# A change to a kernel

A Trainium2 kernel in raw Bass. Each change is traced through the code before it is run; then its result is given, and at the end why.

## The inputs

From the reference program:

~~~python
D_MODEL = 1024
BATCH = 1
SEQ = 512
DEPTH = 2
CHUNK = 64
N_MEM = 256
SB_HEADS = 8
SB_HEAD_DIM = 64
SB_WIDTH = SB_HEADS * SB_HEAD_DIM
SB_BLOCK = 128
CV_WIDTH = D_MODEL // 2
CV_KERNEL = 31
SC_WIDTH = D_MODEL // 2
SC_KERNEL = 3
N_BRANCH = 3
OFF_SB = 0
OFF_CV = OFF_SB + 3 * SB_WIDTH
OFF_SC = OFF_CV + 2 * CV_WIDTH
OFF_GATE = OFF_SC + 3 * SC_WIDTH
IN_WIDTH = OFF_GATE + N_BRANCH * D_MODEL
XA_HEADS = 4
XA_HEAD_DIM = D_MODEL // XA_HEADS
PEER_HEADS = 8
N_KEYS = 128
N_EXPERTS = N_KEYS * N_KEYS
PEER_KEY_DIM = 128
PEER_TOPK = 16
PEER_BLOCK = 128
kernel_name = "hybrid_sb_conformer_shortconv_peer_block"
_drawn_inputs = setup_inputs
def setup_inputs(seed: int = 0) -> dict:
    key = jax.random.key(seed)
    ks = jax.random.split(key, 24)
    f32 = jnp.float32
    nrm = lambda k, shape, s: jax.random.normal(k, shape, f32) * s
    gain = lambda k, shape: 1.0 + 0.01 * jax.random.normal(k, shape, f32)
    L, D = DEPTH, D_MODEL
    return {
        "x": jax.random.normal(ks[0], (BATCH, SEQ, D), f32),
        "mem": jax.random.normal(ks[1], (BATCH, N_MEM, D), f32),
        "norm_mix_g": gain(ks[2], (L, D)),
        "w_in": nrm(ks[3], (L, D, IN_WIDTH), D ** -0.5),
        "conv_dw_w": nrm(ks[4], (L, CV_KERNEL, CV_WIDTH), CV_KERNEL ** -0.5),
        "conv_dw_b": nrm(ks[5], (L, CV_WIDTH), 0.01),
        "conv_ln_g": gain(ks[6], (L, CV_WIDTH)),
        "conv_ln_b": nrm(ks[7], (L, CV_WIDTH), 0.01),
        "sc_w": nrm(ks[8], (L, SC_KERNEL, SC_WIDTH), SC_KERNEL ** -0.5),
        "w_branch": nrm(ks[9], (L, N_BRANCH, SB_WIDTH, D), SB_WIDTH ** -0.5),
        "b_gate": nrm(ks[10], (L, N_BRANCH * D), 0.01),
        "w_out": nrm(ks[11], (L, D, D), D ** -0.5),
        "norm_xa_g": gain(ks[12], (L, D)),
        "norm_mem_g": gain(ks[13], (L, D)),
        "xa_wq": nrm(ks[14], (L, D, D), D ** -0.5),
        "xa_wkv": nrm(ks[15], (L, D, 2 * D), D ** -0.5),
        "xa_wo": nrm(ks[16], (L, D, D), D ** -0.5),
        "norm_ffn_g": gain(ks[17], (L, D)),
        "peer_wq": nrm(ks[18], (L, D, PEER_HEADS * 2 * PEER_KEY_DIM), D ** -0.5),
        "peer_keys": nrm(ks[19], (L, PEER_HEADS, 2, N_KEYS, PEER_KEY_DIM), PEER_KEY_DIM ** -0.5),
        "peer_u": nrm(ks[20], (L, N_EXPERTS, D), D ** -0.5),
        "peer_v": nrm(ks[21], (L, N_EXPERTS, D), PEER_HEADS ** -0.5),
        "final_g": gain(ks[22], (D,)),
    }
def setup_inputs(seed=0):
    import zlib
    import numpy as np
    out = dict(_drawn_inputs(seed))
    spreads = {}
    factors = {'conv_ln_g': 3.082,
     'conv_ln_b': 3.306,
     'b_gate': 3.616,
     'norm_xa_g': 5.547,
     'norm_mem_g': 4.755,
     'final_g': 31.926,
     'norm_ffn_g': 3.615}
    for name, (base, spread) in spreads.items():
        noise = np.random.default_rng([zlib.crc32(name.encode()), seed]).standard_normal(out[name].shape)
        drawn = base * np.exp(spread * noise) if base else spread * noise
        out[name] = __import__('jax').numpy.asarray(drawn.astype(out[name].dtype))
    for name, factor in factors.items():
        out[name] = (out[name] * factor).astype(out[name].dtype)
    return out
~~~

## The kernel

This version passes the check below. Parts that the changes do not touch are left out, as marked.

~~~python
from contextlib import ExitStack
import concourse.bass as bass
from concourse import mybir
P = 128
T = 512
D = 1024
KC = D // P
LAYERS = 2
TB = T // P
N_MEM = 256
MB = N_MEM // P
SB_TILES = 4
# ... lines 13 to 17 left out
PH = 8
LISTS = 2 * PH
NK = 128
TOPK = 16
SEL = PH * TOPK
NEG = -3.0e38
# ... lines 24 to 29 left out
GT = P
DT = T - GT
DB = DT // P
FRONT = 12 + 8 + 12
BACK = 8 + 16 + 8 + 8 + 16
GATES = 3 * KC
PAIRS = NK // 2
FIRST = FRONT // 4 + KC + BACK // 4
GROUPS = P // 16
HALVES = 2 * GROUPS
LEAD = 10
# ... lines 41 to 47 stand in the diff
SELS = (SEL - SEL_EARLY) // (PAIRS // STEPS)
assert SEL_EARLY % GB == 0 and SELS % GB == 0
USES = FIRST + 4 * PAIRS // 4
G1 = FRONT // 4 + KC
ROUNDED = [KC - 1 + 8 + USES - FIRST] * 3 + [8 + USES - FIRST]
STREAM = 4 * PAIRS
HROWS = 16
ROUNDS = 2 * KC
F32 = mybir.dt.float32
F32R = mybir.dt.float32r
BF16 = mybir.dt.bfloat16
# ... lines 59 to 61 left out
AX = mybir.AxisListType
ZW = [T - P * sb for sb in range(TB)]
ZO = [0, 512, 1024, 896]
ZCOLS = sum(ZW)
CONSTS = ("ident", "ones", "negones", "tri", "iota", "negmask", "iota16")
def build_trunk(nc, xT, memT, par_d, const_d, front_d, gates_d, branch_d, back_d, keys_d, expert_d, up_rows, down_rows, outT):
    gate_d = nc.dram_tensor("gate_table", (DB * GROUPS, P, NK, 16), F32, kind="Internal").ap()
    early_d = nc.dram_tensor("early_gelu", (2 * EARLY, P, DT), F32, kind="Internal").ap()
    ctx = ExitStack()
    with ctx:
        def sem(name):
            return ctx.enter_context(nc.semaphore(name))
        top = [(nc.sbuf_base + 63) // 64 * 64]
        def region(size):
            at = top[0]
            top[0] += (size + 31) // 32 * 32
            return at
        def place(name, at, shape, dt):
            return nc.alloc_sbuf_tensor_at(name, [P] + list(shape), dt, offset=at)
# ... lines 81 to 84 left out
        WHI, WLO = region(RING * 4), region(RING * 4)
        whi = place("whi", WHI, [RING], F32R)
        wlo = place("wlo", WLO, [RING], F32R)
        TAIL = 4 * 1024 * 4
        early = (place("early0", RAW + TAIL, [DT], F32), place("early1", WHI + TAIL, [DT], F32))
        selT = place("selT", WLO + TAIL, [3, P], F32)
        h = place("h", region(KC * T * 4), [KC, T], F32)
        XHI, XLO = region(KC * T * 4), region(KC * T * 4)
        xhi = place("xhi", XHI, [KC, T], F32R)
        xlo = place("xlo", XLO, [KC, T], F32R)
        xtok = place("xtok", XHI, [KC, T], F32)[:, :, 0:GT]
        acc = place("acc", XLO, [KC, T], F32)[:, :, 0:GT]
        E = region(24 * T * 4)
        bhi = place("bhi", E, [12, T], F32R)
        blo = place("blo", E + 12 * T * 4, [12, T], F32R)
        sp = place("sp", E + 4 * T * 4, [ZCOLS], F32)
        soft = place("soft", E + 16 * T * 4, [ZCOLS], F32)
        mhi = place("mhi", E + 8192, [KC, N_MEM], F32R)
        mlo = place("mlo", E + 16384, [KC, N_MEM], F32R)
        xvT = place("xvT", E + 24576, [KC, N_MEM], F32)
        xkT = place("xkT", E + 32768, [KC, N_MEM], F32)
        xv = place("xv", E + 40960, [MB, D], F32)
        ohi = place("ohi", E, [KC, T], F32R)
        olo = place("olo", E + 16384, [KC, T], F32R)
# ... lines 109 to 113 left out
        vtok = place("vtok", F + 24576, [TB, T], F32)
# ... lines 115 to 117 left out
        mghi = place("mghi", F, [KC, T], F32R)
        mglo = place("mglo", F + 16384, [KC, T], F32R)
        xqT = place("xqT", F, [KC, T], F32)
        prob = place("prob", F + 16384, [2, TB * N_MEM], F32)
        probT = place("probT", F + 24576, [MB, T], F32)
        gbuf = place("gbuf", E, [2, NK, 16], F32)
        cand = place("cand", E + 16384, [PH, TOPK * TOPK], F32)
        onehot2 = place("onehot2", E + 24576, [HROWS, NK], F32)
        gtile = place("gtile", E, [2, DB * GROUPS, QUAD, 16], F32)
        act_e = place("act_e", E + 24576, [2, 2, DT], F32)
        accd = place("accd", E, [DB, D], F32)
        ubuf = place("ubuf", E + 32768, [GB, KC, GT], F32)
        vbuf = place("vbuf", E + 49152, [GB, KC, GT], F32)
        keys = place("keys", E + 65536, [LISTS, NK], F32)
        gidx = place("gidx", E + 65536, [SEL], U32)
# ... lines 133 to 139 stand in the diff
        vals = place("vals", E + 65536 + 8192, [TB, LISTS, TOPK], F32)
        inds = place("inds", E + 65536 + 12288, [TB, LISTS, TOPK], U32)
        eh = place("eh", E + 65536 + 4096, [2, 2, DT], F32R)
        el = place("el", E + 65536 + 4096 + 2 * 2 * DT * 4, [2, 2, DT], F32R)
        const = place("const", region(6 * 512 + 64), [6 * P + TOPK], F32)
        identb = place("identb", region(256), [P], BF16)
        negmaskb = place("negmaskb", region(256), [P], BF16)
        par = place("par", region(PAR_COLS * 4), [PAR_COLS], F32)
        std = place("std", region(T * 4), [T], F32)
        SQ = region(4 * T * 4)
        sq = place("sq", SQ, [2, T], F32)
        xf = place("xf", SQ + 2 * T * 4, [2, T], F32)
        sg = place("sg", SQ, [3, T], F32)
        pqT = place("pqT", SQ, [2, T], F32)
        rest = place("rest", SQ + 2 * T * 4, [TB, NK], F32)
        UP = region(SB_TILES * (T + 30) * 4 + (T + 2) * 4)
# ... lines 156 to 162 stand in the diff
        ps = ctx.enter_context(nc.psum_tensor("ps", [P, 8, T], F32))
        def acc_bank(tb, half):
            return 2 + 2 * tb + half
        def dot_col(e):
            return small[:, 8 + e % GB:9 + e % GB]
        def gelu_col(e):
            return small[:, 12 + e % GB:13 + e % GB]
        def coef_col(e):
            return small[:, 16 + e % GB:17 + e % GB]
        base_col = small[:, 60:61]
        OUT_BANK = (0, 1, 2, 4, 6, 3, 5, 0)
        def cst(name, w=P):
            k = CONSTS.index(name) * P
            return const[:, k:k + w]
# ... lines 177 to 179 left out
        loaded = [sem(f"loaded{s}") for s in range(4)]
        rounded = [sem(f"rounded{s}") for s in range(4)]
        split = [sem(f"split{s}") for s in range(4)]
        used = [sem(f"used{s}") for s in range(4)]
        x_loaded, par_loaded, const_loaded, mem_loaded, keys_loaded = (
            sem(n) for n in ("x_loaded", "par_loaded", "const_loaded", "mem_loaded", "keys_loaded"))
        consts_ready = sem("consts_ready")
        sq_ready, sq_used, std_ready, xf_ready, xhi_ready, xlo_ready = (
            sem(n) for n in ("sq_ready", "sq_used", "std_ready", "xf_ready", "xhi_ready", "xlo_ready"))
        h_ready = sem("h_ready")
        qkv_copied, vt_done, vt_copied = sem("qkv_copied"), sem("vt_done"), sem("vt_copied")
        z_done, ln_ready, sp_ready, c_done, a_ready, y_done = (
            sem(n) for n in ("z_done", "ln_ready", "sp_ready", "c_done", "a_ready", "y_done"))
        yhi_ready, ylo_ready = sem("yhi_ready"), sem("ylo_ready")
        cv_sig, cv_u, conv_ready = sem("cv_sig"), sem("cv_u"), sem("conv_ready")
        mu_done, dev_ready, dsq_ready, var_done, ln_std, ln_scaled, chi_ready, clo_ready = (
            sem(n) for n in ("mu_done", "dev_ready", "dsq_ready", "var_done", "ln_std", "ln_scaled", "chi_ready", "clo_ready"))
        sc_copied, sc_cx, sc_y, shi_ready, slo_ready = (
            sem(n) for n in ("sc_copied", "sc_cx", "sc_y", "shi_ready", "slo_ready"))
        gate_sig, br_done, br_used, mlo_ready = (sem(n) for n in ("gate_sig", "br_done", "br_used", "mlo_ready"))
        kv_copied, xvt_done, xvt_copied, xq_copied = (sem(n) for n in ("kv_copied", "xvt_done", "xvt_copied", "xq_copied"))
        xs_done, xs_neg, xs_exp, xs_norm, xt_done, xt_copied, xo_done, xohi_ready, xolo_ready = (
            sem(n) for n in ("xs_done", "xs_neg", "xs_exp", "xs_norm", "xt_done", "xt_copied", "xo_done", "xohi_ready", "xolo_ready"))
# ... lines 203 to 208 stand in the diff
        early_stored = [sem(f"early_stored{s}") for s in range(2)]
        w_ready, eh_ready, el_ready = (sem(n) for n in ("w_ready", "eh_ready", "el_ready"))
        gt_loaded = [sem(f"gt_loaded{k}") for k in range(2)]
        act_loaded = [sem(f"act_loaded{k}") for k in range(2)]
        xt_turned, xtok_hi, gidx_ready = sem("xt_turned"), sem("xtok_hi"), sem("gidx_ready")
        u_loaded = [sem(f"u_loaded{k}") for k in range(GB)]
        v_loaded = [sem(f"v_loaded{k}") for k in range(GB)]
        dot_done, coef_ready, axpy_done = sem("dot_done"), sem("coef_ready"), sem("axpy_done")
        down_done, acc_out, acc_out2, acc_turned, h_final = (sem(n) for n in ("down_done", "acc_out", "acc_out2", "acc_turned", "h_final"))
        out_ready, out_stored = sem("out_ready"), sem("out_stored")
# ... lines 219 to 222 left out
        def _(sp_):
# ... lines 224 to 226 left out
            def feed(s, L, use, row, src, width=1024):
                at = eng.snap(row)
                n = eng.snap(L * USES + use)
                eng.wait_ge(split[s], n)
                eng.dma_start(raw[:, SLOT[s]:SLOT[s] + width], src[at]).then_inc(loaded[s], 16)
# ... lines 232 to 285 left out
        def _(pool):
# ... lines 287 to 295 left out
            def low(s, L, count):
                a, b = SLOT[s], SLOT[s] + 1024
                pool.wait_ge(rounded[s], L * ROUNDED[s] + count)
                eng.tensor_tensor(wlo[:, a:b], raw[:, a:b], whi[:, a:b].bitcast(F32), ALU.subtract).then_inc(split[s], 1)
# ... lines 300 to 337 left out
        def _(act):
            A = nc.scalar.activation
# ... lines 340 to 357 left out
            def load_gates(j, q):
                at = act.snap(j * (2 * STEPS) + QUAD * q)
                act.dma_start(gtile[:, q % 2, :, :, :], gate_d[:, :, bass.ds(at, QUAD), :].rearrange("h p a t -> p h a t")).then_inc(gt_loaded[q % 2], 16)
            def load_acts(j, r):
                at = act.snap(j * (2 * STEPS) + 2 * r)
# ... lines 363 to 365 left out
            with act.Fori(0, LAYERS) as L:
# ... lines 367 to 447 left out
                def xs_exps(hd):
                    act.wait_ge(xs_neg, L * XA_HEADS + hd + 1)
                    for tb in range(TB):
                        a = 8 + 4 * (hd % 2) + tb
                        A(prob[:, hd % 2, tb * N_MEM:(tb + 1) * N_MEM],
                          ps[:, tb // 2, (tb % 2) * N_MEM:(tb % 2 + 1) * N_MEM],
                          ACT.Exp, bias=small[:, a:a + 1], accum_out=small[:, a + 8:a + 9]).then_inc(xs_exp, 1)
                def xt_copies(hd):
                    act.wait_ge(xo_done, L * (XA_HEADS * 2) + hd * 2)
                    for m in range(MB):
                        act.wait_ge(xt_done, L * (XA_HEADS * MB) + hd * MB + m + 1)
                        A(probT[:, m, :], ps[:, 4 + m, :], ACT.Copy).then_inc(xt_copied, 1)
                def xo_copies(hd):
                    for c in range(2):
                        act.wait_ge(xo_done, L * (XA_HEADS * 2) + hd * 2 + c + 1)
                        A(ohi[:, 2 * hd + c, :], ps[:, 6 + c, :], ACT.Copy).then_inc(xohi_ready, 1)
# ... lines 464 to 481 left out
                xo_copies(2)
                xt_copies(3)
                xo_copies(3)
                act.wait_ge(h_ready, (L + 1) * ROUNDS)
                norm(L, 3, lambda c: h[:, c, :], T, xhi)
                for l in range(LISTS):
                    panel(l % 4, L, base + 8 + l // 4)
                    if l >= 2:
                        act.wait_ge(score_done, L * LISTS + l - 1)
                    A(pqT[:, l % 2, :], ps[:, l % 4, :], ACT.Copy).then_inc(pq_copied, 1)
                    round_panel(l % 4, L, base + 8 + l // 4 + 1)
                act.wait_ge(xt_turned, L * 2 + 1)
                A(xtok, ps[:, 0:2, :].rearrange("p a (b n) -> p (a b) n", n=GT), ACT.Copy).then_inc(xtok_hi, 1)
                def early_pair(i):
                    for m in range(2):
                        n = 2 * i + m
                        panel(n % 4, L, FIRST + n // 4)
                        act.wait_ge(early_stored[m], (L * EARLY + i) * 16)
                        A(early[m][:, :], ps[:, 5 + m, 0:DT], ACT.Gelu).then_inc(early_ready[m], 1)
# ... lines 501 to 507 stand in the diff
                def row_copies(b, k):
                    y = b * GROUPS + k // 2
                    if k % 2 == 0:
                        act.wait_ge(g_stored[y % 2], (L * (DB * GROUPS // 2) + y // 2) * 16)
# ... lines 512 to 517 stand in the diff
                    act.drain()
                    at = act.snap(j * SELS + (L * 0 + e))
# ... lines 520 to 535 stand in the diff
                    if b + 1 < DB:
                        pick_turn(b + 2)
                    else:
                        for s in range(2):
                            act.wait_ge(g_stored[s], (L + 1) * (DB * GROUPS // 2 * 16))
                        act.nop(nofuse=True)
                        load_gates(L * 0, 0)
                        load_gates(L * 0, 1)
                        load_acts(L * 0, 0)
                        load_acts(L * 0, 1)
                    early_pair(i + HALVES + 1)
                def steps(j, first, last):
                    e = SEL_EARLY
                    for r in range(STEPS):
                        for m in range(2):
                            s = 2 * (r % 2) + m
                            if not (first and r < 2):
                                panel(s, L, j * (STEPS // 2) + (FIRST + PAIRS // 2 + r // 2 - 1))
                                round_panel(s, L, j * (STEPS // 2) + (FIRST + PAIRS // 2 + r // 2))
                        act.wait_ge(w_ready, L * PAIRS + j * STEPS + (r + 1))
                        A(eh[:, r % 2, :, :], weighted[:, :, :], ACT.Copy).then_inc(eh_ready, 1)
                        if first and r == 2:
                            for m in range(2):
                                act.wait_ge(early_stored[m], (L + 1) * (EARLY * 16))
                            act.nop(nofuse=True)
# ... lines 561 to 564 left out
                        while e < SEL_EARLY + SELS * (r + 1) // STEPS:
                            coef(e, j)
                            e += 1
                steps(L * 0, True, False)
                with act.Fori(1, PAIRS // STEPS - 1) as j:
                    steps(j, False, False)
                steps(L * 0 + (PAIRS // STEPS - 1), False, True)
                for half in range(2):
                    for tb in range(2):
                        act.wait_ge(down_done, L * (2 * DB - 1) + half * DB + tb + 1)
                        A(accd[:, tb, half * T:(half + 1) * T], ps[:, acc_bank(tb, half), :], ACT.Copy).then_inc(acc_out, 1)
            norm(LAYERS, 0, lambda c: h[:, c, :], T, None, LAYERS * KC)
        @block.vector
        def _(dve):
            V = nc.vector
            TT, TS, STT = V.tensor_tensor, V.tensor_scalar, V.scalar_tensor_tensor
# ... lines 581 to 583 left out
            def low(n):
                s = n % 4
                a = SLOT[s]
                dve.wait_ge(rounded[s], L * ROUNDED[s] + ((KC - 1 if s < 3 else 0) + 8 + n // 4 + 1))
                TT(wlo[:, a:a + 1024], raw[:, a:a + 1024], whi[:, a:a + 1024].bitcast(F32), ALU.subtract).then_inc(split[s], 1)
# ... lines 589 to 591 left out
            def norm(L, k, src, w, g, lo, hi):
# ... lines 593 to 595 left out
                def low(c):
                    dve.wait_ge(xhi_ready, L * NORMS + k * KC + c + 1)
                    TT(lo[:, c, :], xf[:, c % 2, 0:w], hi[:, c, :].bitcast(F32), ALU.subtract).then_inc(xlo_ready, 1)
# ... lines 599 to 616 left out
            with dve.Fori(0, LAYERS) as L:
# ... lines 618 to 626 left out
                def taps(ct, lo, hi):
                    for k in range(lo, hi):
                        drain()
                        w = pc("cw", ct * CV_TAPS + k)
                        if k == 0:
                            ins = TS(conv[:, ct, :], upad[:, ct, 0:T], w, pc("cb", ct), ALU.mult, ALU.add)
                        else:
                            ins = STT(out=conv[:, ct, :], in0=upad[:, ct, k:k + T], scalar=w, in1=conv[:, ct, :], op0=ALU.mult, op1=ALU.add)
# ... lines 635 to 686 left out
                def merge(dt, order, last):
# ... lines 688 to 698 left out
                    V.tensor_copy(mghi[:, dt, :], sg[:, 0, :])
                    drain()
                    TT(mglo[:, dt, :], sg[:, 0, :], mghi[:, dt, :].bitcast(F32), ALU.subtract).then_inc(mlo_ready, 1)
# ... lines 702 to 705 left out
                def residual(use, part=range(KC)):
                    for i in part:
                        panel(i % 4, L, use + i // 4)
                        TT(h[:, i, :], h[:, i, :], ps[:, i % 4, :], ALU.add).then_inc(h_ready, 1)
# ... lines 710 to 715 left out
                def softmax(hd):
                    a = 8 + 4 * (hd % 2)
                    dve.wait_ge(xs_done, L * XA_HEADS + hd + 1)
                    V.tensor_reduce(small[:, a + 16:a + 20], ps[:, 0:2, :].rearrange("p a (b m) -> p (a b) m", b=2), AX.X, ALU.max)
                    drain()
                    TS(small[:, a:a + 4], small[:, a + 16:a + 20], -1.0, None, ALU.mult).then_inc(xs_neg, 1)
                    dve.wait_ge(xs_exp, (L * XA_HEADS + hd + 1) * TB)
                    V.reciprocal(small[:, a + 24:a + 28], small[:, a + 8:a + 12])
                    drain()
                    for tb in range(TB):
                        TS(prob[:, hd % 2, tb * N_MEM:(tb + 1) * N_MEM], prob[:, hd % 2, tb * N_MEM:(tb + 1) * N_MEM],
                           small[:, a + 24 + tb:a + 25 + tb], None, ALU.mult).then_inc(xs_norm, 1)
                for hd in range(XA_HEADS + 1):
                    if hd < XA_HEADS:
                        softmax(hd)
                    if hd:
                        for c in range(2 * hd - 2, 2 * hd):
                            dve.wait_ge(xohi_ready, L * KC + c + 1)
# ... lines 734 to 739 stand in the diff
                    for tb in range(TB):
                        V.max(vals[:, tb, l, 0:8], scores[tb])
                    drain()
                    for tb in range(TB):
                        V.match_replace(rest[:, tb, :], vals[:, tb, l, 0:8], scores[tb], NEG)
                    for tb in range(TB):
                        V.max_index(inds[:, tb, l, 0:8], vals[:, tb, l, 0:8], scores[tb]).then_inc(score_used, 1)
                    drain()
                    for tb in range(TB):
                        V.max(vals[:, tb, l, 8:16], rest[:, tb, :])
                    drain()
                    for tb in range(TB):
                        V.max_index(inds[:, tb, l, 8:16], vals[:, tb, l, 8:16], rest[:, tb, :])
# ... lines 753 to 803 stand in the diff
                                           op0=ALU.mult, op1=ALU.add, accum_out=dot_col(e)).then_inc(dot_done, 1)
                def axpy(e):
# ... lines 806 to 856 stand in the diff
                            drain()
                    if b + 1 < DB:
                        drain()
                        pick_gaps(b + 2)
                    for m in range(2):
                        low(2 * (i + HALVES) + m)
                    if b + 1 < DB:
                        pick_shares(b + 2, eidx[:, 2, :]).then_inc(pick_ready, 1)
                    for m in range(2):
                        low(2 * (i + HALVES + 1) + m)
                def by_group(x):
                    return x.rearrange("p m (h t) -> p m h t", t=16)
                e = SEL_EARLY
                for r in range(PAIRS):
                    k, q = r % 2, r // 4 % 2
                    drain()
                    dve.wait_ge(act_loaded[k], (L * (PAIRS // 2) + r // 2 + 1) * 16)
                    dve.wait_ge(gt_loaded[q], (L * (PAIRS // 8) + r // 8 + 1) * 16)
                    TT(by_group(weighted[:, :, :]), by_group(act_e[:, k, :, :]),
                       gtile[:, q, :, 2 * (r % 4):2 * (r % 4) + 2, :].rearrange("p h m t -> p m h t"), ALU.mult).then_inc(w_ready, 1)
                    first = e
                    while e < SEL_EARLY + (SEL - SEL_EARLY) * (r + 1) // PAIRS:
                        dot(e)
                        e += 1
                    low(2 * PAIRS + 2 * r)
                    dve.wait_ge(eh_ready, L * PAIRS + r + 1)
                    TT(el[:, k, :, :], weighted[:, :, :], eh[:, k, :, :].bitcast(F32), ALU.subtract).then_inc(el_ready, 1)
                    low(2 * PAIRS + 2 * r + 1)
                    for n in range(first - 1, e - 1):
                        axpy(n)
                        if n + 2 < e:
                            drain()
                drain()
                axpy(SEL - 1)
                for half in range(2):
                    if half:
                        panel(3, L, USES - 1)
                    else:
                        dve.wait_ge(down_done, L * (2 * DB - 1) + 3)
                    V.tensor_copy(accd[:, 2, half * T:(half + 1) * T], ps[:, acc_bank(2, half), :]).then_inc(acc_out2, 1)
                for c in range(KC):
                    dve.wait_ge(acc_turned, L * KC + c + 1)
                    TT(h[:, c, :], h[:, c, :], ps[:, OUT_BANK[c], :], ALU.add).then_inc(h_final, 1)
            dve.wait_ge(std_ready, LAYERS * 4 + 1)
            V.reciprocal(std[:, :], std[:, :])
            drain()
            for c in range(KC):
                STT(out=h[:, c, :], in0=h[:, c, :], scalar=pc("fin_g", c), in1=std[:, :], op0=ALU.mult, op1=ALU.mult).then_inc(out_ready, 1)
        @block.tensor
        def _(pe):
            MM, TR = nc.tensor.matmul, nc.tensor.transpose
            def linear(s, L, use, out, ahi, alo, chunks=range(KC), w0=0, done=None, part=None, each=None, t0=0):
                part = part or range(len(chunks))
                if part[0] == 0:
                    pe.wait_ge(split[s], L * USES + use + 1)
                for i in part:
# ... lines 913 to 916 left out
                    for n, (w, x) in enumerate(((whi, ahi), (whi, alo), (wlo, ahi))):
                        ins = MM(out, w[:, a:a + P], x[:, c, t0:], start=(i == 0 and n == 0), stop=(i == len(chunks) - 1 and n == 2))
                if part[-1] == len(chunks) - 1:
                    ins.then_inc(used[s] if done is None else done, 1)
            def norm(L, k, w):
                for c in range(KC):
                    pe.wait_ge(sq_ready, L * NORMS + k * KC + c + 1)
                    MM(ps[:, 7, 0:w], cst("ones"), sq[:, c % 2, 0:w], start=(c == 0), stop=(c == KC - 1)).then_inc(sq_used, 1)
            pe.wait_ge(consts_ready, 4)
            pe.nop(nofuse=True)
            with pe.Fori(0, LAYERS) as L:
# ... lines 928 to 935 left out
                for b in range(TB):
                    for t in range(SB_TILES):
                        ins = TR(ps[:, 4 + b, t * P:(t + 1) * P], vT[:, t, b * P:(b + 1) * P], cst("ident"))
# ... lines 939 to 951 left out
                for hd in range(SB_HEADS):
                    r, tile = 64 * (hd % 2), hd // 2
                    pe.wait_ge(a_ready, L * SB_HEADS + hd)
                    for sb in range(TB):
                        z = zps[:, ZO[sb]:ZO[sb] + ZW[sb]]
                        MM(z, kT[r:r + 64, tile, sb * P:(sb + 1) * P], qT[r:r + 64, tile, sb * P:T], start=(sb != 3), stop=False, skip_group_check=True)
                        ins = MM(z[:, 0:P], identb[:, :], negmaskb[:, :], start=False, stop=False, skip_group_check=True)
# ... lines 959 to 962 left out
                    for sb in range(TB - 1, -1, -1):
# ... lines 964 to 966 left out
                        ins = MM(z, cst("tri"), sp[:, ZO[sb]:ZO[sb] + ZW[sb]], start=False, stop=True, skip_group_check=True)
# ... lines 968 to 971 left out
                    for sb in range(TB):
                        ins = MM(ps[r:r + 64, 7, sb * P:T], vtok[:, sb, hd * 64:(hd + 1) * 64], soft[:, ZO[sb]:ZO[sb] + ZW[sb]],
# ... lines 974 to 983 left out
                for ct in range(SB_TILES):
                    ins = MM(ps[:, 6, :], cst("ones"), conv[:, ct, :], start=(ct == 0), stop=(ct == SB_TILES - 1))
# ... lines 986 to 1026 left out
                def xa_scores(hd):
                    pe.wait_ge(xs_exp, (L * XA_HEADS + hd) * TB)
                    pe.wait_ge(xq_copied, L * KC + 2 * hd + 2)
                    for tb in range(TB):
                        for c in range(2):
                            ins = MM(ps[:, tb // 2, (tb % 2) * N_MEM:(tb % 2 + 1) * N_MEM],
                                     xqT[:, 2 * hd + c, tb * P:(tb + 1) * P], xkT[:, 2 * hd + c, :], start=(c == 0), stop=(c == 1))
                    ins.then_inc(xs_done, 1)
                def xa_turn(hd):
                    pe.wait_ge(xs_norm, (L * XA_HEADS + hd + 1) * TB)
                    pe.wait_ge(xt_copied, L * (XA_HEADS * MB) + hd * MB)
                    for m in range(MB):
                        for tb in range(TB):
                            a = tb * N_MEM + m * P
                            ins = TR(ps[:, 4 + m, tb * P:(tb + 1) * P], prob[:, hd % 2, a:a + P], cst("ident"))
                        ins.then_inc(xt_done, 1)
                def xa_out(hd):
                    pe.wait_ge(xt_copied, L * (XA_HEADS * MB) + (hd + 1) * MB)
                    pe.wait_ge(xolo_ready, L * KC + 2 * hd)
                    for c in range(2):
                        for m in range(MB):
                            ins = MM(ps[:, 6 + c, :], xv[:, m, (2 * hd + c) * P:(2 * hd + c + 1) * P], probT[:, m, :], start=(m == 0), stop=(m == MB - 1))
# ... lines 1049 to 1053 left out
                for m in range(MB):
                    for c in range(KC):
                        ins = TR(ps[:, 4 + 2 * m + c // 4, (c % 4) * P:(c % 4 + 1) * P], xvT[:, c, m * P:(m + 1) * P], cst("ident"))
# ... lines 1057 to 1099 left out
                def score(l):
# ... lines 1101 to 1103 left out
                    for tb in range(TB):
                        ins = MM(ps[:, 4 + l % 4, tb * NK:(tb + 1) * NK], pqT[:, l % 2, tb * P:(tb + 1) * P], keys[:, l, :], start=True, stop=True)
# ... lines 1106 to 1111 left out
                for n, x in enumerate((xhi, xlo)):
                    for c in range(KC):
                        ins = TR(ps[:, 2 * n + c // 4, (c % 4) * P:(c % 4 + 1) * P], x[:, c, 0:GT].bitcast(F32), cst("ident"))
                    ins.then_inc(xt_turned, 1)
                def early_pair(i, parity, use):
                    for m in range(2):
                        pe.wait_ge(early_ready[m], L * EARLY + i)
                        linear(2 * parity + m, L, FIRST + use, ps[:, 5 + m, 0:DT], xhi, xlo, t0=GT)
                def turn(t):
                    pe.wait_ge(pick_ready, L * DB + t)
                    for q in range(3):
                        ins = TR(ps[:, 4, q * P:(q + 1) * P], eidx[:, q, :], cst("ident"))
# ... lines 1124 to 1132 left out
                for b in range(DB):
                    at = LEAD + b * BLOCK
# ... lines 1135 to 1151 left out
                def down(r, parity, use, first=False, last=False):
                    pe.wait_ge(el_ready, L * PAIRS + r + 1)
                    for m in range(2):
                        s = 2 * parity + m
                        pe.wait_ge(split[s], L * USES + use + (FIRST + PAIRS // 2 + 1))
                        for half in range(2):
                            a = SLOT[s] + half * T
                            for tb in range(DB):
                                w = slice(tb * P, (tb + 1) * P)
                                for q, (x, v) in enumerate(((eh, whi), (eh, wlo), (el, whi))):
                                    ins = MM(ps[:, acc_bank(tb, half), :], x[:, parity, m, w], v[:, a:a + T],
# ... lines 1163 to 1174 left out
                for c in range(KC):
# ... lines 1176 to 1180 left out
                    for t in range(TB):
                        ins = TR(ps[:, OUT_BANK[c], t * P:(t + 1) * P], accd[:, t - 1, c * P:(c + 1) * P] if t else acc[:, c, :], cst("ident"))
                    ins.then_inc(acc_turned, 1)
            norm(LAYERS, 0, T)
def kernel(**inputs):
# ... lines 1186 to 1209 left out
    low = (i[:, None] >= i[None, :]).astype(np.float32)
    const = np.concatenate([
        np.eye(P, dtype=np.float32), np.ones((P, P), np.float32), -np.ones((P, P), np.float32),
        -low, np.tile(i, (P, 1)), low * np.float32(-1e30), np.tile(i[:TOPK], (P, 1))], axis=1)
    L = LAYERS
# ... lines 1215 to 1240 left out
~~~

## The check

Each version is built for the chip and then run in the instruction-level simulator with its race detector on. The run must end, and the outputs must be finite and agree with the reference within bounds. A version can fail by a data race, a semaphore race, a deadlock, NaN or inf, wrong values, a read of memory that it has not written, or a refusal by the build. The simulator fills memory that was never written with NaN and refuses most reads of bytes that still belong to an earlier tile.

## Change 1, to the kernel above

~~~diff
--- before.py
+++ after.py
@@ -41,7 +41,8 @@
 BLOCK = HALVES + 2
 EARLY = PAIRS
 assert LEAD + DB * BLOCK == EARLY
-SEL_EARLY = DB * HALVES
+SELS_OF = (1, 1, 2)
+SEL_EARLY = sum(SELS_OF) * HALVES
 GB = 4
 QUAD = 8
 STEPS = 16
@@ -133,7 +134,7 @@
         gsel = place("gsel", E + 65536 + 512, [SEL], F32)
         weighted = place("weighted", E + 65536 + 1024, [2, DT], F32)
         S = E + 65536 + 4096
-        picks = place("picks", S, [SEL], F32)
+        picks2 = (place("picks0", S, [SEL], F32), place("picks1", S + 3584, [SEL], F32))
         pick_i = place("pick_i", S + 512, [SEL], U32)
         rank = place("rank", S + 1024, [2, SEL], U32)
         eidx = place("eidx", S + 2048, [3, SEL], F32)
@@ -156,7 +157,7 @@
         upad = place("upad", UP, [SB_TILES, T + 30], F32)
         cpad = place("cpad", UP + SB_TILES * (T + 30) * 4, [T + 2], F32)
         mem = place("mem", UP, [KC, N_MEM], F32)
-        lookup = place("lookup", UP, [2, TOPK, TOPK], F32)
+        lookup = place("lookup", UP, [2, 2 * TOPK, TOPK], F32)
         small = place("small", region(64 * 4), [64], F32)
         assert top[0] <= nc.sbuf_usable_end, (top[0], nc.sbuf_usable_end)
         onehot1 = place("onehot1", SQ, [HROWS, NK], F32)
@@ -203,6 +204,7 @@
         pq_copied, score_done, score_used, top_ready = (sem(n) for n in ("pq_copied", "score_done", "score_used", "top_ready"))
         pick_diff, pick_exp, pick_ready, selT_done, selT_ready = (
             sem(n) for n in ("pick_diff", "pick_exp", "pick_ready", "selT_done", "selT_ready"))
+        hot_ready = sem("hot_ready")
         rows_ready, rows_free, g_copied = (sem(n) for n in ("rows_ready", "rows_free", "g_copied"))
         g_stored = [sem(f"g_stored{k}") for k in range(2)]
         early_ready = [sem(f"early_ready{s}") for s in range(2)]
@@ -501,7 +503,7 @@
                         round_panel(n % 4, L, FIRST + n // 4 + 1)
                 def pick_weights(t):
                     act.wait_ge(pick_diff, L * TB + t + 1)
-                    A(picks[:, :], picks[:, :], ACT.Exp).then_inc(pick_exp, 1)
+                    A(picks2[t % 2][:, :], picks2[t % 2][:, :], ACT.Exp).then_inc(pick_exp, 1)
                 def pick_turn(t):
                     act.wait_ge(selT_done, L * DB + t)
                     A(selT[:, :, :].rearrange("p a b -> p (a b)"), ps[:, 4, 0:3 * P], ACT.Copy).then_inc(selT_ready, 1)
@@ -512,6 +514,10 @@
                     for q in range(2 * k, 2 * k + 2):
                         act.wait_ge(rows_free, (L * DB + b) * P + (4 * q + 4 + HROWS))
                         A(gbuf[:, y % 2, :, 4 * (q % 4):4 * (q % 4) + 4], ps[:, q % 4, :].rearrange("p (t n) -> p n t", t=4), ACT.Copy).then_inc(g_copied, 1)
+                def shares(b, k):
+                    act.wait_ge(hot_ready, L * (DB * HALVES) + b * HALVES + k + 1)
+                    for t in range(8 * k, 8 * k + 8):
+                        A(onehot1[:, t % HROWS, :], onehot1[:, t % HROWS, :], ACT.Copy, scale=selT[:, 2, t:t + 1]).then_inc(rows_ready, 1)
                 def coef(e, j=0):
                     act.wait_ge(dot_done, L * SEL + j * SELS + (e + 1))
                     A(gelu_col(e), dot_col(e), ACT.Gelu)
@@ -520,16 +526,22 @@
                     A(coef_col(e), gelu_col(e), ACT.Copy, scale=gsel[:, bass.ds(at, 1)]).then_inc(coef_ready, 1)
                 for i in range(LEAD):
                     early_pair(i)
-                    if i == 3 or i == 7:
+                    if i == 2 or i == 7:
                         pick_weights(i // 4)
                     if i == LEAD - 2:
                         pick_turn(1)
+                e = 0
                 for b in range(DB):
                     i = LEAD + b * BLOCK
+                    shares(b, 0)
                     for k in range(HALVES):
                         early_pair(i + k)
-                        coef(b * HALVES + k)
+                        for _ in range(SELS_OF[b]):
+                            coef(e)
+                            e += 1
                         row_copies(b, k)
+                        if k + 1 < HALVES:
+                            shares(b, k + 1)
                         if k == HALVES - 2 and b + 1 < DB:
                             pick_weights(b + 2)
                     early_pair(i + HALVES)
@@ -734,6 +746,56 @@
                             TT(olo[:, c, :], ps[:, 6 + c % 2, :], ohi[:, c, :].bitcast(F32), ALU.subtract).then_inc(xolo_ready, 1)
                 residual(FRONT // 4 + KC + 8)
                 norm(L, 3, lambda c: h[:, c, :], T, "ffn_g", xlo, xhi)
+                def pick(t, k):
+                    picks = picks2[t % 2]
+                    drain()
+                    if k % 4 < 2:
+                        hd = k // 4 * 2 + k % 4
+                        a, z = slice(hd * TOPK, hd * TOPK + 8), slice(hd * TOPK + 8, (hd + 1) * TOPK)
+                        c3 = cand[:, hd, :].rearrange("p (i j) -> p i j", i=TOPK)
+                        TT(c3, vals[:, t, 2 * hd, :].unsqueeze(2).to_broadcast([P, TOPK, TOPK]),
+                           vals[:, t, 2 * hd + 1, :].unsqueeze(1).to_broadcast([P, TOPK, TOPK]), ALU.add)
+                        drain()
+                        V.max(picks[:, a], cand[:, hd, :])
+                        drain()
+                        V.max_index(pick_i[:, a], picks[:, a], cand[:, hd, :])
+                        V.match_replace(cand[:, hd, :], picks[:, a], cand[:, hd, :], NEG)
+                        drain()
+                        V.max(picks[:, z], cand[:, hd, :])
+                        drain()
+                        V.max_index(pick_i[:, z], picks[:, z], cand[:, hd, :])
+                        return
+                    two = slice(k // 4 * 2 * TOPK, (k // 4 * 2 + 2) * TOPK)
+                    l4 = lookup[:, :, :, :].rearrange("p q (h k) j -> p q h k j", h=2)
+                    i4 = inds[:, t, k // 4 * 4:k // 4 * 4 + 4, :].rearrange("p (h q) j -> p q h j", q=2)
+                    def chosen(q):
+                        TT(l4[:, q], l4[:, q], i4[:, q].unsqueeze(2).to_broadcast([P, 2, TOPK, TOPK]), ALU.mult)
+                    if k % 4 == 2:
+                        TS(rank[:, 0, two], pick_i[:, two], 4, None, ALU.logical_shift_right)
+                        TS(rank[:, 1, two], pick_i[:, two], TOPK - 1, None, ALU.bitwise_and)
+                        drain()
+                        TT(lookup[:, :, :, :], rank[:, :, two].unsqueeze(3).to_broadcast([P, 2, 2 * TOPK, TOPK]),
+                           cst("iota16", TOPK).unsqueeze(1).unsqueeze(1).to_broadcast([P, 2, 2 * TOPK, TOPK]), ALU.is_equal)
+                        drain()
+                        chosen(0)
+                    else:
+                        chosen(1)
+                        drain()
+                        V.tensor_reduce(eidx[:, 0:2, two], lookup[:, :, :, :], AX.X, ALU.add)
+                def pick_gaps(t):
+                    p3 = picks2[t % 2][:, :].rearrange("p (h k) -> p h k", k=TOPK)
+                    V.tensor_copy(small[:, 40:48], p3[:, :, 0])
+                    drain()
+                    TT(p3, p3, small[:, 40:48].unsqueeze(2).to_broadcast([P, PH, TOPK]), ALU.subtract).then_inc(pick_diff, 1)
+                def pick_shares(t, out):
+                    p3 = picks2[t % 2][:, :].rearrange("p (h k) -> p h k", k=TOPK)
+                    dve.wait_ge(pick_exp, L * TB + t + 1)
+                    V.tensor_reduce(small[:, 48:56], p3, AX.X, ALU.add)
+                    drain()
+                    V.reciprocal(small[:, 40:48], small[:, 48:56])
+                    drain()
+                    return TT(out.rearrange("p (h k) -> p h k", k=TOPK), p3,
+                              small[:, 40:48].unsqueeze(2).to_broadcast([P, PH, TOPK]), ALU.mult)
                 for l in range(LISTS):
                     hold(score_done, L * LISTS + l + 1)
                     scores = [ps[:, 4 + l % 4, tb * NK:(tb + 1) * NK] for tb in range(TB)]
@@ -753,51 +815,8 @@
                     if l >= LISTS - 4:
                         low(l - (LISTS - 4))
                     drain()
-                def pick(t, k):
-                    hd = k // 2
-                    a, z = slice(hd * TOPK, hd * TOPK + 8), slice(hd * TOPK + 8, (hd + 1) * TOPK)
-                    both = slice(hd * TOPK, (hd + 1) * TOPK)
-                    drain()
-                    if k % 2 == 0:
-                        c3 = cand[:, hd, :].rearrange("p (i j) -> p i j", i=TOPK)
-                        TT(c3, vals[:, t, 2 * hd, :].unsqueeze(2).to_broadcast([P, TOPK, TOPK]),
-                           vals[:, t, 2 * hd + 1, :].unsqueeze(1).to_broadcast([P, TOPK, TOPK]), ALU.add)
-                        drain()
-                        V.max(picks[:, a], cand[:, hd, :])
-                        drain()
-                        V.max_index(pick_i[:, a], picks[:, a], cand[:, hd, :])
-                        V.match_replace(cand[:, hd, :], picks[:, a], cand[:, hd, :], NEG)
-                        drain()
-                        V.max(picks[:, z], cand[:, hd, :])
-                        drain()
-                        V.max_index(pick_i[:, z], picks[:, z], cand[:, hd, :])
-                    else:
-                        TS(rank[:, 0, both], pick_i[:, both], 4, None, ALU.logical_shift_right)
-                        TS(rank[:, 1, both], pick_i[:, both], TOPK - 1, None, ALU.bitwise_and)
-                        drain()
-                        for q in range(2):
-                            TT(lookup[:, q, :, :], rank[:, q, both].unsqueeze(2).to_broadcast([P, TOPK, TOPK]),
-                               cst("iota16", TOPK).unsqueeze(1).to_broadcast([P, TOPK, TOPK]), ALU.is_equal)
-                        drain()
-                        for q in range(2):
-                            TT(lookup[:, q, :, :], lookup[:, q, :, :],
-                               inds[:, t, 2 * hd + q, :].unsqueeze(1).to_broadcast([P, TOPK, TOPK]), ALU.mult)
-                        drain()
-                        for q in range(2):
-                            V.tensor_reduce(eidx[:, q, both], lookup[:, q, :, :], AX.X, ALU.add)
-                p3 = picks[:, :].rearrange("p (h k) -> p h k", k=TOPK)
-                def pick_gaps(t):
-                    V.tensor_copy(small[:, 40:48], p3[:, :, 0])
-                    drain()
-                    TT(p3, p3, small[:, 40:48].unsqueeze(2).to_broadcast([P, PH, TOPK]), ALU.subtract).then_inc(pick_diff, 1)
-                def pick_shares(t, out):
-                    dve.wait_ge(pick_exp, L * TB + t + 1)
-                    V.tensor_reduce(small[:, 48:56], p3, AX.X, ALU.add)
-                    drain()
-                    V.reciprocal(small[:, 40:48], small[:, 48:56])
-                    drain()
-                    return TT(out.rearrange("p (h k) -> p h k", k=TOPK), p3,
-                              small[:, 40:48].unsqueeze(2).to_broadcast([P, PH, TOPK]), ALU.mult)
+                    if l >= LISTS // 2:
+                        pick(0, l - LISTS // 2)
                 def dot(e):
                     dve.wait_ge(u_loaded[e % GB], (L * (SEL // GB) + e // GB + 1) * 16)
                     V.tensor_tensor_reduce(out=ubuf[:, e % GB, :, :], in0=ubuf[:, e % GB, :, :], in1=xtok, scale=1.0, scalar=0.0,
@@ -806,51 +825,52 @@
                     dve.wait_ge(v_loaded[e % GB], (L * (SEL // GB) + e // GB + 1) * 16)
                     dve.wait_ge(coef_ready, L * SEL + e + 1)
                     STT(out=acc, in0=vbuf[:, e % GB, :, :], scalar=coef_col(e), in1=acc, op0=ALU.mult, op1=ALU.add).then_inc(axpy_done, 1)
-                for k in range(HALVES):
-                    pick(0, k)
-                    if k == HALVES - 1:
+                n = 0
+                for t, k in [(0, k) for k in range(LISTS // 2, HALVES)] + [(1, k) for k in range(HALVES)]:
+                    pick(t, k)
+                    n += 1
+                    if (t, k) == (0, HALVES - 1):
                         drain()
                         STT(out=eidx[:, 2, :], in0=eidx[:, 0, :], scalar=float(NK), in1=eidx[:, 1, :], op0=ALU.mult, op1=ALU.add)
                         pick_gaps(0)
                         drain()
                         TS(gidx[:, :], eidx[:, 2, :], base_col, None, ALU.add).then_inc(gidx_ready, 1)
-                    if k % 4 == 3:
-                        low(4 + k // 4 * 2)
-                        low(5 + k // 4 * 2)
-                drain()
-                TS(base_col, base_col, float(NK * NK), None, ALU.add)
-                dve.wait_ge(xtok_hi, L + 1)
-                dve.wait_ge(xt_turned, L * 2 + 2)
-                TT(xtok, xtok, ps[:, 2:4, :].rearrange("p a (b n) -> p (a b) n", n=GT), ALU.add)
-                V.memset(acc, 0.0)
-                pick_shares(0, gsel[:, :])
-                for k in range(HALVES):
-                    pick(1, k)
-                    if k == HALVES - 1:
+                        drain()
+                        TS(base_col, base_col, float(NK * NK), None, ALU.add)
+                        dve.wait_ge(xtok_hi, L + 1)
+                        dve.wait_ge(xt_turned, L * 2 + 2)
+                        TT(xtok, xtok, ps[:, 2:4, :].rearrange("p a (b n) -> p (a b) n", n=GT), ALU.add)
+                        V.memset(acc, 0.0)
+                    if (t, k) == (1, HALVES - 1):
                         drain()
                         pick_gaps(1)
-                    if k % 4 == 3:
-                        low(12 + k // 4 * 2)
-                        low(13 + k // 4 * 2)
+                    if n % 3 == 0:
+                        low(2 * (n // 3 + 1))
+                        low(2 * (n // 3 + 1) + 1)
+                    if n == 12:
+                        pick_shares(0, gsel[:, :])
                 pick_shares(1, eidx[:, 2, :]).then_inc(pick_ready, 1)
-                def onehots(b, k, part):
-                    for t in range(8 * k + part.start, 8 * k + part.stop):
-                        dve.wait_ge(rows_free, (L * DB + b) * P + (t + 1))
-                        TS(onehot2[:, t % HROWS, :], cst("iota"), selT[:, 1, t:t + 1], None, ALU.is_equal)
-                        TS(onehot1[:, t % HROWS, :], cst("iota"), selT[:, 0, t:t + 1], selT[:, 2, t:t + 1],
-                           ALU.is_equal, ALU.mult).then_inc(rows_ready, 1)
+                def onehots(b, k):
+                    at = 8 * k % HROWS
+                    dve.wait_ge(rows_free, (L * DB + b) * P + (8 * k + 8))
+                    for q, hot in ((1, onehot2), (0, onehot1)):
+                        ins = TT(hot[:, at:at + 8, :], selT[:, q, 8 * k:8 * k + 8].unsqueeze(2).to_broadcast([P, 8, NK]),
+                                 cst("iota").unsqueeze(1).to_broadcast([P, 8, NK]), ALU.is_equal)
+                    ins.then_inc(hot_ready, 1)
+                e = 0
                 for b in range(DB):
                     i = LEAD + b * BLOCK
                     hold(selT_ready, L * DB + b + 1)
                     for k in range(HALVES):
-                        e = b * HALVES + k
                         low(2 * (i + k))
-                        dot(e)
-                        onehots(b, k, range(0, 4))
-                        low(2 * (i + k) + 1)
-                        onehots(b, k, range(4, 8))
-                        if e:
-                            axpy(e - 1)
+                        onehots(b, k)
+                        for n in range(SELS_OF[b]):
+                            dot(e)
+                            if n == 0:
+                                low(2 * (i + k) + 1)
+                            if e:
+                                axpy(e - 1)
+                            e += 1
                         if b + 1 < DB:
                             pick(b + 2, k)
                         else:
~~~

### Trace

**Step 1. The hunks in order.**
1. Constants: `SELS_OF = (1, 1, 2)` makes `SEL_EARLY` 4*16 = 64 instead of 48.
2. `picks` becomes `picks2`, at `S` and `S + 3584`.
3. `lookup` doubles to `[2, 32, 16]`, 4096 bytes at `UP`.
4. New semaphore `hot_ready`.
5. ACT: `pick_weights` uses `picks2[t % 2]`; new `shares` scales `onehot1` in place and now increments `rows_ready`; `coef` runs `SELS_OF[b]` times; `pick_weights(0)` moves to i == 2.
6. DVE: `pick`, `pick_gaps` and `pick_shares` are defined before the list loop, with lookups for two heads at once.
7. DVE: `pick(0, l - 8)` now runs inside the list loop for l = 8..15.
8. DVE: a merged loop for the remaining picks, the `low` calls on n % 3; `onehots` in two wide `TT`s; `SELS_OF[b]` dots per half.

**Step 2. Constants.** FRONT = 32, BACK = 56, FIRST = 8+8+14 = 30, DB = 3, HALVES = 16, BLOCK = 18, and LEAD + 54 = 64 = EARLY. SELS = (128-64)/(64/16) = 16. The assertion `SEL_EARLY % GB == 0 and SELS % GB == 0` gives 64 % 4 = 0 and 16 % 4 = 0, so it holds.

**Step 3. Do the two `picks` overlap their neighbours?** Relative to S: picks0 0..512, pick_i 512..1024, rank 1024..2048, eidx 2048..3584, picks1 3584..4096. `vals` starts at E+65536+8192, which is S+4096. The new tile fits the gap among these names. What else lies on those bytes matters in step 5.

**Step 4. `lookup`.** It ends at UP+4096. `mem` at `UP` already spans 8192 bytes of the same region, so no new neighbour is reached. `rank[:, :, two].unsqueeze(3)` gives [P, 2, 32, 16], and `l4[:, q]` and `i4[:, q].unsqueeze(2)` broadcast to [P, 2, 16, 16]. The reduction gives [P, 2, 32], matching `eidx[:, 0:2, two]`. Shapes agree.

**Step 5. What shares bytes with the pick scratch?** `keys = place("keys", E + 65536, [LISTS, NK], F32)` covers 16*128*4 = 8192 bytes from E+65536. List l lies at E+65536+512*l, and S = E+65536+4096 is the start of list 8. So picks0 is keys list 8, pick_i is list 9, rank is lists 10 and 11, eidx is lists 12 to 14, and picks1 is list 15. PE reads these bytes in `score`: `pqT[:, l % 2, tb * P:(tb + 1) * P], keys[:, l, :]`. Before the change every `pick` came after the list loop, whose last `hold(score_done, L * LISTS + l + 1)` covers l = 15 and so all sixteen scores. The removed position carried that ordering.

**Step 6. Run the new loop at l = 8, L = 0.** DVE holds for `score_done` 9, which covers score(0) to score(8). It then does the four-block top-16 work and calls `pick(0, 0)`: hd = 0, a = 0:8, z = 8:16. `V.max(picks[:, a], ...)` writes list 8, whose reader score(8) is finished. `V.max_index(pick_i[:, a], picks[:, a], cand[:, hd, :])` writes bytes 0..32 of list 9. Its reader is score(9), whose `score_done` count would be 10. Does any other DVE wait up to there cover 10? `low` inside the loop begins only at l = 12, and `pick` itself contains drains and no semaphore wait. A drain empties DVE's own pipe and says nothing of PE. Nothing printed orders this write after the score(9) read.

**Step 7. Could the reverse order be guaranteed instead?** If PE were made to wait for DVE's pick, the accesses would be ordered but the keys would be destroyed. DVE's `score_used` increments in iteration 8 are attached to the first `max_index` calls, before `pick`, so even a wait on those would not follow the write. The lines 1101-1103 that open `score` are left out, but a PE-side wait cannot make DVE's write come after PE's read; only a DVE wait can, and the DVE lines are printed. ACT's `act.wait_ge(score_done, L * LISTS + l - 1)` paces pqT only. The Trainium skill's architecture page states that the engines run their own streams in parallel and meet only through semaphores, so the pair stays unordered.

**Step 8. Middle and last trips.** At l = 10, `pick(0, 2)` writes `rank[:, 0, two]` (list 10, read) and `rank[:, 1, two]` (list 11) with only count 11 held, so score(11) is open. At l = 11, `pick(0, 3)` writes `eidx[:, 0:2, two]`, lists 12 and 13, with count 12 held; score(12) and score(13) are open. By l = 15 count 16 is held and the hazard ends. Should a late score lose the contest, it multiplies by indices instead of keys, giving wrong values as well.

**Step 9. `cand` at its new, earlier time.** `cand` lies at E+16384, over `olo`. The residual before the norm takes `panel` for each of its output tiles, so the projection that consumes `olo` has finished. That place closes.

**Step 10. `low` counts in the merged loop.** t = 0 gives k = 8..15 and t = 1 gives 16 more, so n runs 1..24. n % 3 == 0 fires for n//3 = 1..8, issuing low(4) to low(19), the same set as before. The n = 12 `pick_shares(0)` waits for the Exp after ACT's early_pair(2), which uses panels 4 and 5; low(4) and low(5) ran at n = 3. `pick_shares(1)` needs early_pair(7), panels 14 and 15, issued at n = 18. No cycle shows.

**Step 11. Onehots and shares.** `onehots` waits `rows_free` at 8k+8 of the block and signals `hot_ready` on the later `onehot1` write. ACT waits the matching count before scaling in place, with `selT[:, 2, t:t + 1]` as a legal [P, 1] scale. `shares(b, k)` precedes `row_copies(b, k)` in ACT order, so the rows that the copies wait for have been issued. The next `pick_turn` comes after ACT's waits for all 16 halves, so DVE's `selT` reads are covered.

**Step 12. Weighing.** The `keys` overlap occurs on every run of both layers at l = 8 and precedes all the later new code. A detector that goes by ordering should report pick_i against keys list 9; corrupted scores would be the second symptom. The other places traced close, so a data race between DVE and PE in SBUF is the forecast.

Verdict before the run: it fails with a data race (chance of passing: 4 in 100).

### Result

The version failed with a data race.

~~~text
RaceCondition: Single-core race (core 0)
WRITE(pick_i_98) without proper synchronization with prior op READ(keys_92) which is PE instruction #3224, but this WRITE is only synchronized with PE instructions through #3196.
Prior Instruction I-15746 :  PE Matmult out=[dt.float32@ps_set+2944:[[4096, 128], [1, 128]]] in=[dt.float32@keys_92_set+1152:[[2048, 128], [1, 128]], dt.float32@pqT_113_set+896:[[1024, 128], [1, 128]]] start_tensor_calc=True stop_tensor_calc=True tile_size=(128, 128) tile_position=(0, 0)  update:S[score_done]++1
Current Instruction I-9357 : DVE MaxIndex out=[dt.uint32@pick_i_98_set:[[128, 128], [1, 8]]] in=[dt.float32@picks0_96_set:[[128, 128], [1, 8]], dt.float32@cand_85_set:[[2048, 128], [1, 256]]] 
~~~

## Trying a fix

Steps 5 and 6 found this: at l = 8 `max_index` writes `pick_i`, list 9, while score(9) reads `keys` at element 1152 = 9*128. Moving `keys` onto `vbuf`'s first 8192 bytes also clears `rank`, `eidx` and `picks1`; gathers there need `gidx`, written after all scores.

~~~diff
--- before.py
+++ after.py
@@ -130,5 +130,5 @@
         ubuf = place("ubuf", E + 32768, [GB, KC, GT], F32)
         vbuf = place("vbuf", E + 49152, [GB, KC, GT], F32)
-        keys = place("keys", E + 65536, [LISTS, NK], F32)
+        keys = place("keys", E + 49152, [LISTS, NK], F32)
         gidx = place("gidx", E + 65536, [SEL], U32)
         gsel = place("gsel", E + 65536 + 512, [SEL], F32)
~~~

The keys end at E+57344, clear of all pick scratch, so the early picks need no wait on open scores. The new risk is the unseen keys load: those bytes are likely chunks 0 to 3 of `xqT`, read by the scores of heads 0 and 1, before any safe overwrite of `prob`, so its old wait should cover them. The `vbuf` gathers likely follow `gidx_ready`. A fault in the later onehot or count changes may still show. Chance of passing: 82 in 100.

The patched version failed with a data race.

~~~text
RaceCondition: Single-core race (core 0)
READ(acc_59) without proper synchronization with prior op WRITE(acc_59) which is DVE instruction #1256, but this READ is only synchronized with DVE instructions through #1255.
Prior Instruction I-10845 : DVE TensorScalarPtr wait:S[coef_ready]>=R[DVE_tmp_10842] out=[dt.float32@acc_59_set:[[4096, 128], [512, 8], [1, 128]]] in=[dt.float32@vbuf_91_set+3072:[[4096, 128], [1, 1024]], dt.float32@small_119_set+19:[[64, 128], [1, 1]], dt.float32@acc_59_set:[[4096, 128], [512, 8], [1, 128]]] op0=AluOpType.mult reverse0=False op1=AluOpType.add reverse1=False apply_transpose=False is_tensor_scalar_addr=False is_scalar_tensor_tensor=True is_tensor_tensor_scan=False negate_second_output=False  update:S[axpy_done]++1
[cut]
~~~

### A second try, on top of the first

The run no longer reports `keys`: that fault is gone, and one behind it shows. The prior write is an `axpy` with `vbuf` slot 3 (3072 = 3*1024) and `small` column 19, `coef_col` of e % 4 = 3. The reader's line is cut; it is likely the next `axpy`. With `SELS_OF = (1, 1, 2)`, block b = 2 starts at e = 32: `axpy(31)`, `dot(33)`, then `axpy(32)`, which reads and writes `acc` with no `drain()` between, and 31 % 4 = 3. Blocks 0 and 1 make one `axpy` a half, parted by `pick`'s drain, and block 2 drains only at the half's end. A repair must complete the first `axpy` before the second. A drain on the n = 1 trip does it in all sixteen halves; the later `PAIRS` loop already drains.

~~~diff
--- before.py
+++ after.py
@@ -869,4 +869,6 @@
                             if n == 0:
                                 low(2 * (i + k) + 1)
+                            else:
+                                drain()
                             if e:
                                 axpy(e - 1)
~~~

The drain follows `dot(e)` and precedes `axpy(e - 1)` on the second trip, so `acc` is complete before it is read again. It adds no semaphore wait and changes no count, so no new deadlock is expected. Faults past the start of block 2 remain possible: the left-out gather pacing with 64 early selections, the `PAIRS` loop from e = 64, and the second layer. The printed counts agree there, which makes a pass likely. Chance of passing: 85 in 100.

The patched version passed the check.

The pass confirms both patches together: moving `keys` and adding the drain cure the two faults and keep all of the change. The patched version was not run on a chip. The first try guessed at left-out lines for the `keys` load and the `vbuf` gathers, and the second for the cut reader; the pass agrees but does not show those lines.

## Why change 1 failed

Two rules decide the case. First, engines run independently and meet only at semaphores, as the Trainium skill's overview states, so a write over bytes that PE still reads has to follow a wait whose count covers that read. Before the change, each `pick` came after the list loop, whose last hold covered all sixteen scores.

Second, program order on the Vector engine does not by itself order a read after the write just before it. The Trainium skill's VectorE page says that the pipeline flush after each instruction does not make this safe. Before the change every block made one `axpy` per half, and a `drain()` stood between any two, so `acc` was complete at each read. In block 2, two selections in a half put two `axpy` calls between one such `drain()` and the next.

A chip is exposed to the first fault too, since a late score would multiply by indices; how often was not run. For the second, `dot(e)` stands between the two `axpy` calls, and the skill's page reports that one intervening instruction removed the stale reads it measured. Whether a chip would go wrong there was not run.

The trace in hindsight. Steps 5 and 6 decided the first failure and hold. These recount and hold as well: `rank` on lists 10 and 11, `eidx` on 12 to 14, `picks1` on 15, and the 24 trips giving low(4) to low(19). Step 7 set the left-out opening of `score` aside soundly, because only a DVE wait could order the write after the read.

Step 12 closed too early with "The other places traced close". The trace never followed the two `axpy` calls that `SELS_OF[b]` puts into each half of block 2, and the first fault hid that race on `acc`.

The patched version keeps the merged loop, `shares` and the place of `cand`, so its pass agrees with steps 9 to 11. Step 9 still leans on `panel`, whose body is left out. The later overwrites of lists 11 to 13 in step 8 were not run alone.

To carry over. When work moves into a loop that still has a producer or reader ahead of it, lay its scratch addresses over the buffers that later trips read, and compare the semaphore count held with the trip that reads those bytes last. When a trip count rises from one to two, check that whatever completed the first update still stands before the second.
